# A change to a kernel

A Trainium2 kernel in Tile. Each change is traced through the code before it is run; then its result is given, and at the end why.

## The inputs

From the reference program:

~~~python
D_MODEL = 1024
BATCH = 1
SEQ = 512
DEPTH = 2
POOL_GROUPS = 4
POOL_WINDOWS = (2, 4, 8, 16)
POOL_WIDTH = 3 * D_MODEL // 8
POOL_GROUP_DIM = POOL_WIDTH // POOL_GROUPS
CONV_WIDTH = 3 * D_MODEL // 8
HEAD_DIM = 64
DIL_CONFIGS = ((128, 1), (512, 4), (2048, 16))
HEADS_PER_GROUP = 4
ATTN_HEADS = HEADS_PER_GROUP * len(DIL_CONFIGS)
ATTN_WIDTH = ATTN_HEADS * HEAD_DIM
ATTN_OUT_WIDTH = HEADS_PER_GROUP * HEAD_DIM
ROT_DIM = HEAD_DIM // 4
ROPE_THETA = 500000.0
QUERY_BLOCK = 128
N_BRANCHES = 3
IN_SPLITS = (POOL_WIDTH, CONV_WIDTH, CONV_WIDTH, CONV_WIDTH, ATTN_WIDTH, ATTN_WIDTH, ATTN_WIDTH, N_BRANCHES * D_MODEL)
IN_WIDTH = POOL_WIDTH + 3 * CONV_WIDTH + 3 * ATTN_WIDTH + N_BRANCHES * D_MODEL
MEM_LEN = 256
MEM_HEADS = 4
MEM_HEAD_DIM = D_MODEL // 8
MEM_WIDTH = MEM_HEADS * MEM_HEAD_DIM
D_FF = ((8 * D_MODEL // 3 + 127) // 128) * 128
CONV_K = 3
RMS_EPS = 1e-6
GRID_W = 64
CTX_LEN = 256
ROPE_THETA_2 = 10000.0
NORM_EPS = 1e-6
NEG_INF = -1e30
C_V = 64
def setup_inputs(seed=0):
    out = dict(first_inputs(seed))
    for name, value in second_inputs(seed + 1).items():
        if name != "x":
            out[name + "_2"] = value
    return out
def setup_inputs(seed=0):
    import zlib
    import numpy as np
    out = dict(_drawn_inputs(seed))
    spreads = {}
    factors = {'ada_b_2': 5.683,
     'norm_g_2': 3.206,
     'ab_sink_2': 64.0,
     'diff_lambda_2': 8.0,
     'diff_subln_g_2': 8.0,
     'mla_q_norm_g_2': 8.0,
     'mla_kv_norm_g_2': 7.593}
    for name, (base, spread) in spreads.items():
        noise = np.random.default_rng([zlib.crc32(name.encode()), seed]).standard_normal(out[name].shape)
        drawn = base * np.exp(spread * noise) if base else spread * noise
        out[name] = jnp.asarray(drawn.astype(out[name].dtype))
    for name, factor in factors.items():
        out[name] = (out[name] * factor).astype(out[name].dtype)
    return out
~~~

## The kernel

This version passes the check below. Parts that the changes do not touch are left out, as marked.

~~~python
import math
from contextlib import ExitStack
import numpy as np
import concourse.bass as bass
import concourse.tile as tile
from concourse import mybir
from concourse.masks import make_identity
from concourse._compat import with_exitstack
F32 = mybir.dt.float32
R = mybir.dt.float32r
BF = mybir.dt.bfloat16
I32 = mybir.dt.int32
AF = mybir.ActivationFunctionType
ALU = mybir.AluOpType
AX = mybir.AxisListType
PSUM = bass.MemoryType.PSUM
P = 128
S = 512
D = 1024
KC = D // P
DEPTH = 2
NF = 22
EPS = 1e-6
NEG = -1e30
NT = S // P
def f32(ap):
    return ap.bitcast(F32)
class Net:
    def __init__(self, tc, ctx, I, out):
        self.tc, self.nc, self.I, self.out = tc, tc.nc, I, out
        nc = self.nc
        e = ctx.enter_context
        self.const = e(tc.tile_pool(name="const", bufs=1))
        self.ps = e(tc.tile_pool(name="psum", bufs=4, space=PSUM))
        self.sm = e(tc.tile_pool(name="small", bufs=6))
        self.ident = self.const.tile([P, P], F32, name="ident")
        make_identity(nc, self.ident)
        self.identb = self.const.tile([P, P], BF, name="identb")
        nc.vector.tensor_copy(self.identb, self.ident)
        self.mhalf = self.const.tile([P, 8], F32, name="mhalf")
        nc.vector.memset(self.mhalf, -0.5)
    def psum(self):
        return self.ps.tile([P, 2, 512], F32, name="ps")
    def copy(self, out, in_, scale=1.0):
        return self.nc.scalar.activation(out, in_, AF.Copy, scale=scale)
    def sub(self, out, a, b):
        return self.nc.vector.tensor_tensor(out, a, b, op=ALU.subtract)
    def split(self, hi, lo, src):
        self.copy(hi, src)
        self.sub(lo, src, f32(hi))
    def wload(self, src):
        n = src.shape[1]
        raw = self.rawp.tile([P, 1024], F32, name="raw")
        hi = self.wp.tile([P, 1024], R, name="whi")
        lo = self.wp.tile([P, 1024], R, name="wlo")
        self.nc.sync.dma_start(raw[:, :n], src)
        self.split(hi[:, :n], lo[:, :n], raw[:, :n])
        return hi, lo
    def mm3(self, ps, l, r, first, last):
        mm = self.nc.tensor.matmul
        mm(ps, lhsT=l[0], rhs=r[0], start=first, stop=False)
        mm(ps, lhsT=l[0], rhs=r[1], start=False, stop=False)
        mm(ps, lhsT=l[1], rhs=r[0], start=False, stop=last)
    def gain(self, row):
        g = self.gp.tile([P, D], F32, name="g")
        self.nc.sync.dma_start(g, row.partition_broadcast(P))
        return g
    def rstd(self, ms, n=1):
        r = self.sm.tile([P, 8], F32, name="rstd")
        self.nc.gpsimd.tensor_scalar(r[:, :n], ms, 1.0, EPS, op0=ALU.mult, op1=ALU.add)
        self.nc.gpsimd.tensor_tensor(r[:, :n], r[:, :n], self.mhalf[:, :n], op=ALU.pow)
        return r[:, :n]
    def meansq(self, src, n=D):
        ms = self.sm.tile([P, 1], F32, name="ms")
        junk = self.t2.tile([P, D], BF, name="t2")
        self.nc.scalar.activation(junk[:, :n], src, AF.Square, scale=n ** -0.5, accum_out=ms)
        return ms
    def to_T(self, src, hT, t):
        ps = self.psum()
        for kc in range(KC):
            self.nc.tensor.transpose(ps[:, kc // 4, (kc % 4) * P : (kc % 4 + 1) * P], src[:, kc * P : (kc + 1) * P], self.ident)
        for h in range(2):
            v = ps[:, h].rearrange("p (k t) -> p k t", k=4)
            sl = (slice(None), slice(4 * h, 4 * h + 4), slice(t * P, (t + 1) * P))
            self.split(hT[0][sl], hT[1][sl], v)
    def prenorm(self, x, g, hT, t, shift=None):
        r = self.rstd(self.meansq(x))
        h = self.big.tile([P, D], F32, name="big")
        self.nc.vector.scalar_tensor_tensor(h, x, r, g, op0=ALU.mult, op1=ALU.mult)
        if shift is not None:
            self.nc.vector.tensor_tensor(h, h, shift, op=ALU.add)
        self.to_T(h, hT, t)
    def postnorm(self, x, y, g):
        r = self.rstd(self.meansq(y))
        yg = self.big.tile([P, D], F32, name="big")
        self.nc.vector.tensor_tensor(yg, y, g, op=ALU.mult)
        self.nc.vector.scalar_tensor_tensor(x, yg, r, x, op0=ALU.mult, op1=ALU.add)
    def new_hT(self, n=S):
        return (self.hp.tile([P, KC, n], R, name="hThi"), self.hp.tile([P, KC, n], R, name="hTlo"))
    def projT(self, ps, unit, hT, kcs, col=0, n=S, w=P, off=0, first=True, last=True):
        for i, kc in enumerate(kcs):
            c = off + i * col
            self.mm3(ps, (unit[0][:, c : c + w], unit[1][:, c : c + w]), (hT[0][:, kc, :n], hT[1][:, kc, :n]),
                     first and i == 0, last and i == len(kcs) - 1)
    def out_part(self, acts, wsrc, ntile, yps, first, last, epi):
        nc = self.nc
        units = [self.wload(w) for w in wsrc]
        for t in range(ntile):
# ... lines 109 to 117 left out
            elif first:
                yps[t] = self.u4.tile([P, D], F32, name="u4")
# ... lines 120 to 124 left out
    def setup1(self):
        nc, I = self.nc, self.I
        c = self.const
        self.x = []
        xv = I["x"].rearrange("(j b) d -> b j d", b=4)
        for b in range(4):
            t = c.tile([P, D], F32, name=f"x{b}")
            nc.sync.dma_start(t, xv[b])
            self.x.append(t)
    def rope1(self):
        nc, I = self.nc, self.I
        c = self.c1
        self.cos2 = c.tile([P, 4, 16], F32, name="cos2")
        self.sin2 = c.tile([P, 4, 16], F32, name="sin2")
        with self.tc.tile_pool(name="ropetmp", bufs=1) as tp:
            pi = tp.tile([P, 4], I32, name="pi")
            nc.sync.dma_start(pi, I["positions"].rearrange("o (p b) -> (o p) b", b=4))
            pf = tp.tile([P, 4], F32, name="pf")
            nc.vector.tensor_copy(pf, pi)
            inv = tp.tile([P, 8], F32, name="inv")
            nc.sync.dma_start(inv, I["inv_freq"].partition_broadcast(P))
            r = tp.tile([P, 4, 8], F32, name="r")
# ... lines 147 to 153 left out
            n = tp.tile([P, 4, 8], F32, name="n")
# ... lines 155 to 162 left out
            a = tp.tile([P, 4, 8], F32, name="a")
# ... lines 164 to 169 left out
    def consts1(self):
        nc, I, c = self.nc, self.I, self.c1
        self.mask0 = c.tile([P, 7 * P], BF, name="mask0")
        self.mask12 = c.tile([P, 2 * P], BF, name="mask12")
        with self.tc.tile_pool(name="masktmp", bufs=1) as tp:
            m = tp.tile([P, 9 * P], F32, name="m")
            nc.sync.dma_start(m, I["mask1"])
            nc.vector.tensor_copy(self.mask0, m[:, : 7 * P])
            nc.vector.tensor_copy(self.mask12, m[:, 7 * P :])
        self.poolc = c.tile([P, 3, 2, 17], F32, name="poolc")
        nc.sync.dma_start(self.poolc, I["poolc"])
    def tok_proj(self, hT, wsrc, ntile, n, evac, nk=KC):
        half = (ntile + 1) // 2
        pss = [self.psum() for _ in range(half)]
        for u in range((nk + 1) // 2):
            w = self.wload(wsrc[u])
            for k in range(min(2, nk - 2 * u)):
                kc = 2 * u + k
                for t in range(ntile):
                    self.mm3(pss[t // 2][:, t % 2, :n], (hT[0][:, kc, t * P : (t + 1) * P], hT[1][:, kc, t * P : (t + 1) * P]),
                             (w[0][:, k * n : k * n + n], w[1][:, k * n : k * n + n]), kc == 0, kc == nk - 1)
        for i, ps in enumerate(pss):
            evac(i, ps)
    def attn1(self, l, p, hT, oT):
        nc, I = self.nc, self.I
        W = I["w_qkv"]
        work = self.work
        sc = 64 ** -0.5
        vt = work.tile([P, 4, 384], F32, name="vt")
        toks = []
        for w in range(2):
            tok = work.tile([P, 4, 384], F32, name="tok")
            self.tok_proj(hT, W[l, p, w], 4, 384, lambda i, ps, tok=tok: self.copy(tok[:, 2 * i : 2 * i + 2], ps[:, :, :384]))
            U = tok.rearrange("p b (h d) -> p b h d", d=64)
            A = work.tile([P, 4, 6, 16], F32, name="ropeA")
            B = work.tile([P, 4, 6, 16], F32, name="ropeB")
# ... lines 206 to 212 left out
            toks.append(tok)
        self.tok_proj(hT, W[l, p, 2], 4, 384, lambda i, ps: self.copy(vt[:, 2 * i : 2 * i + 2], ps[:, :, :384]))
        T0, T12 = [], []
        for tok in toks:
            ps = self.psum()
            for b in range(4):
                nc.tensor.transpose(ps[:, 0, b * P : (b + 1) * P], tok[:, b, 0:P], self.ident)
            t0 = self.qk.tile([P, 2, 512], R, name="qk")
            self.split(t0[:, 0], t0[:, 1], ps[:, 0])
            T0.append(t0)
            ps = self.psum()
            for g in range(2):
                for b in range(4):
                    nc.tensor.transpose(ps[:, g, b * P : (b + 1) * P], tok[:, b, (g + 1) * P : (g + 2) * P], self.ident)
            t12 = self.qk.tile([P, 2, 512], F32, name="qk")
            nc.vector.tensor_copy(t12, ps)
            T12.append(t12)
        q0, k0 = T0
        q12, k12 = T12
        pso = self.psum()
        for half in range(2):
            PTs = [work.tile([P, 6, 256], F32, name="PT", bufs=2) for _ in range(2)]
            for b in (2 * half, 2 * half + 1):
                for hl in range(2):
                    rows = slice(64 * hl, 64 * hl + 64)
                    qs = slice(b * P, (b + 1) * P)
                    ps = self.psum()
                    self.mm3(ps[:, 0], (q0[rows, 0, qs], q0[rows, 1, qs]), (k0[rows, 0], k0[rows, 1]), True, False)
                    nc.tensor.matmul(ps[:, 0], lhsT=self.identb, rhs=self.mask0[:, (3 - b) * P : (7 - b) * P], start=False, stop=True)
                    for g in range(2):
# ... lines 243 to 247 left out
                    pt = self.psum()
                    for k in range(6):
                        nc.tensor.transpose(pt[:, k // 4, (k % 4) * P : (k % 4 + 1) * P], Pt[:, k * P : (k + 1) * P], self.ident)
                    dst = PTs[hl][:, :, (b % 2) * P : (b % 2 + 1) * P]
                    src = pt.rearrange("p a b -> p (a b)")[:, :768].rearrange("p (k q) -> p k q", k=6)
                    if hl:
                        self.copy(dst, src)
                    else:
                        nc.vector.tensor_copy(dst, src)
            mm = nc.tensor.matmul
# ... lines 258 to 268 left out
    def softmax(self, sv, n, scale, sink=None):
        nc = self.nc
        m = self.sm.tile([P, 1], F32, name="m")
        nc.vector.reduce_max(m, sv, axis=AX.X)
        nm = self.sm.tile([P, 1], F32, name="nm")
        nc.vector.tensor_scalar(nm, m, -scale, None, op0=ALU.mult)
        Pt = self.work.tile([P, 768], F32, name="P", bufs=2)
        den = self.sm.tile([P, 1], F32, name="den")
        nc.scalar.activation(Pt[:, :n], sv, AF.Exp, bias=nm, scale=scale, accum_out=den)
        nc.vector.reciprocal(den, den)
        nc.gpsimd.tensor_scalar(Pt[:, :n], Pt[:, :n], den, 1.0, op0=ALU.mult, op1=ALU.mult)
        return Pt
    def shifts(self, dst, src, k):
        if k in (1, 2):
            return [(dst[:, k:4, :], src[:, 0 : 4 - k, :]), (dst[:, 0:k, 1:], src[:, 4 - k : 4, : P - 1])]
        j = k // 4
        return [(dst[:, :, j:], src[:, :, : P - j])]
    def conv3(self, c, u, w):
        nc = self.nc
        nc.scalar.activation(c, u, AF.Identity, scale=w[:, 2:3])
        for k in (1, 2):
            for d, s in self.shifts(c, u, k):
                nc.vector.scalar_tensor_tensor(d, s, w[:, 2 - k : 3 - k], d, op0=ALU.mult, op1=ALU.add)
    def mix1(self, l):
        tc, nc, I = self.tc, self.nc, self.I
        with ExitStack() as ctx:
            e = ctx.enter_context
            self.wp = e(tc.tile_pool(name="w", bufs=4))
            self.gp = e(tc.tile_pool(name="g", bufs=2))
            self.u4 = e(tc.tile_pool(name="u4", bufs=8))
            self.t2 = e(tc.tile_pool(name="t2", bufs=7))
            work = e(tc.tile_pool(name="cw", bufs=1))
            g = self.gain(I["norm_mix_pre"][l])
            hT = self.new_hT()
            with tc.tile_pool(name="big", bufs=2) as self.big:
# ... lines 304 to 306 left out
            with tc.tile_pool(name="attn", bufs=1) as self.work, tc.tile_pool(name="qk", bufs=4) as self.qk:
                for p in range(2):
                    oT.append(self.u4.tile([P, 2, 512], R, name="u4"))
                    self.attn1(l, p, hT, oT[p])
            cw = work.tile([P, 3, 3], F32, name="cw")
            nc.sync.dma_start(cw, I["conv_b_w"][l])
            pscale = work.tile([P, 3], F32, name="pscale")
            nc.sync.dma_start(pscale, I["pool_scale"][l])
            bT = []
            for c in range(3):
# ... lines 317 to 319 left out
                bx = self.t2.tile([P, 4, P], F32, name="t2")
                self.copy(bx, ua[:, 0].rearrange("p (b j) -> p b j", b=4))
                u = self.t2.tile([P, 4, P], F32, name="t2")
                nc.vector.tensor_tensor(u, bx, ua[:, 1].rearrange("p (b j) -> p b j", b=4), op=ALU.mult)
                cv = self.t2.tile([P, 4, P], F32, name="t2")
# ... lines 325 to 329 left out
                t = self.u4.tile([P, 2, 512], R, name="u4")
# ... lines 331 to 333 left out
            for c in range(3):
                ps = self.psum()
                self.projT(ps[:, 0], self.wload(I["w_pool"][l, c]), hT, range(KC), col=P)
                u = self.t2.tile([P, 4, P], F32, name="t2")
                self.copy(u, ps[:, 0].rearrange("p (b j) -> p b j", b=4))
                cur, keep = u, []
                for i, k in enumerate((1, 2, 4, 8)[: c + 2]):
                    nxt = self.t2.tile([P, 4, P], F32, name="t2")
# ... lines 342 to 346 left out
                t = self.t2.tile([P, 4, P], F32, name="t2")
# ... lines 348 to 352 left out
                tt = self.u4.tile([P, 2, 512], R, name="u4")
# ... lines 354 to 359 left out
            for c in range(3):
# ... lines 361 to 364 left out
                t = self.u4.tile([P, 2, 512], R, name="u4")
                self.scaled_split(t, ps[:, 0], pscale[:, c : c + 1])
                aT.append(t)
            mp = e(tc.tile_pool(name="mT", bufs=KC))
            self.big = e(tc.tile_pool(name="big", bufs=2))
            mT = []
            for d in range(KC):
# ... lines 372 to 375 left out
                for br in range(3):
                    ps = self.psum()
                    self.projT(ps[:, 0], self.wload(I["w_gate"][l, br * KC + d]), hT, range(KC), col=P)
                    th = self.t2.tile([P, 512], F32, name="t2")
# ... lines 380 to 384 left out
                    n = self.t2.tile([P, 512], F32, name="t2")
# ... lines 386 to 389 left out
                t = mp.tile([P, 2, 512], R, name="mT")
# ... lines 391 to 400 left out
    def mem1(self, l):
        tc, nc, I = self.tc, self.nc, self.I
        with ExitStack() as ctx:
            e = ctx.enter_context
            self.wp = e(tc.tile_pool(name="w", bufs=5))
            self.gp = e(tc.tile_pool(name="g", bufs=2))
            self.u4 = e(tc.tile_pool(name="u4", bufs=8))
            self.t2 = e(tc.tile_pool(name="t2", bufs=2))
            self.big = e(tc.tile_pool(name="big", bufs=2))
            mp = e(tc.tile_pool(name="mem", bufs=1))
            g = self.gain(I["norm_memkv"][l])
            mT = (mp.tile([P, KC, 256], R, name="mThi"), mp.tile([P, KC, 256], R, name="mTlo"))
            for t in range(2):
                m = self.big.tile([P, D], F32, name="big")
                nc.sync.dma_start(m, I["mem"][t * P : (t + 1) * P])
                self.prenorm(m, g, mT, t)
            kT = mp.tile([P, 4, 2, 256], R, name="kT")
# ... lines 418 to 422 left out
            V = (mp.tile([P, 2, 512], R, name="Vhi"), mp.tile([P, 2, 512], R, name="Vlo"))
# ... lines 424 to 429 left out
            qT = [self.u4.tile([P, 2, 512], R, name="u4") for _ in range(4)]
            oT = [self.u4.tile([P, 2, 512], R, name="u4") for _ in range(4)]
            for half in range(2):
                cs = slice(half * 256, half * 256 + 256)
                PT = (mp.tile([P, 8, 256], R, name="PThi"), mp.tile([P, 8, 256], R, name="PTlo"))
# ... lines 435 to 439 left out
                for t in (2 * half, 2 * half + 1):
# ... lines 441 to 445 left out
                    Pt = self.big.tile([P, 4, 256], F32, name="big")
# ... lines 447 to 463 left out
    def softmax4(self, Pt, sv, scale, nsink=None, group=4):
        nc = self.nc
        m = self.sm.tile([P, 4], F32, name="m4")[:, :group]
        nc.vector.reduce_max(m, sv, axis=AX.X)
        nm = self.sm.tile([P, 4], F32, name="nm4")[:, :group]
        nc.vector.tensor_scalar(nm, m, -scale, None, op0=ALU.mult)
        if nsink is not None:
            nc.vector.tensor_tensor(nm, nm, nsink, op=ALU.min)
        den = self.sm.tile([P, 4], F32, name="den4")[:, :group]
        for h in range(group):
            nc.scalar.activation(Pt[:, h], sv[:, h], AF.Exp, bias=nm[:, h : h + 1], scale=scale, accum_out=den[:, h : h + 1])
        if nsink is not None:
            es = self.sm.tile([P, 4], F32, name="es4")[:, :group]
            nc.vector.tensor_tensor(es, nm, nsink, op=ALU.subtract)
            nc.scalar.activation(es, es, AF.Exp)
            nc.vector.tensor_tensor(den, den, es, op=ALU.add)
        nc.vector.reciprocal(den, den)
        for h in range(group):
            nc.gpsimd.tensor_scalar(Pt[:, h], Pt[:, h], den[:, h : h + 1], 1.0, op0=ALU.mult, op1=ALU.mult)
    def ffn1(self, l):
        tc, nc, I = self.tc, self.nc, self.I
        last_layer = l == DEPTH - 1
        with ExitStack() as ctx:
            e = ctx.enter_context
            self.wp = e(tc.tile_pool(name="w", bufs=6))
            self.gp = e(tc.tile_pool(name="g", bufs=2))
            self.u4 = e(tc.tile_pool(name="u4", bufs=10))
            self.t2 = e(tc.tile_pool(name="t2", bufs=6))
            self.big = e(tc.tile_pool(name="big", bufs=2))
            cp = e(tc.tile_pool(name="cw", bufs=1))
            cw = cp.tile([P, NF, 3], F32, name="cw")
# ... lines 495 to 507 left out
            for n in (5, 5, 5, 4, 3):
                acts = []
                for f in range(f0, f0 + n):
# ... lines 511 to 513 left out
                    c = self.t2.tile([P, 4, P], F32, name="t2")
# ... lines 515 to 517 left out
                    a = self.t2.tile([P, 512], F32, name="t2")
                    nc.vector.tensor_tensor(a, cf, ps[:, 1], op=ALU.mult)
                    t = self.u4.tile([P, 2, 512], R, name="u4")
# ... lines 521 to 531 left out
    def reorder(self):
        nc = self.nc
        d = self.dram.tile([S, D], F32, name="xd")
        for b in range(4):
            nc.sync.dma_start(d[b * P : (b + 1) * P], self.x[b])
        for t in range(4):
            for b in range(4):
                nc.sync.dma_start(self.x[t][32 * b : 32 * b + 32], d[b * P + 32 * t : b * P + 32 * t + 32])
    def scaled_split(self, t, ps, s):
        full = self.t2.tile([P, 512], F32, name="t2")
        self.nc.scalar.activation(full, ps, AF.Identity, scale=s)
        self.split(t[:, 0], t[:, 1], full)
    def ada_setup(self):
        nc, I = self.nc, self.I
        raw = self.const.tile([P, 2, KC], F32, name="craw")
        nc.sync.dma_start(raw[:, 0], I["c_2"].rearrange("o (k p) -> p (o k)", p=P))
        nc.sync.dma_start(raw[:, 1], I["c_ctx_2"].rearrange("(k p) -> p k", p=P))
        self.cT = self.const.tile([P, KC, 32], F32, name="cT")
        nc.gpsimd.memset(self.cT, 0.0)
        nc.scalar.activation(self.cT[:, :, 0:2].rearrange("p k r -> p r k"), raw, AF.Silu)
        self.ada = [self.dram.tile([2, 6 * D], F32, name=f"ada{l}") for l in range(DEPTH)]
    def ada_rows(self, l, pool):
        nc, I = self.nc, self.I
        W = I["ada_w_2"][l]
        bias = pool.tile([P, 3, 512], F32, name="adab")
# ... lines 557 to 561 left out
        for s in range(3):
            ps = self.psum()[:, 0]
            for kc in range(KC):
                for u in range(2):
                    raw = pool.tile([P, 1024], F32, name="adaw", bufs=3)
# ... lines 567 to 574 left out
    def ada_row(self, l, row, i):
        t = self.gp.tile([P, D], F32, name="g")
        self.nc.sync.dma_start(t, self.ada[l][row, i * D : (i + 1) * D].partition_broadcast(P))
        return t
    def mod_gain(self, l, gi, row, i):
        g = self.gain(self.I["norm_g_2"][l, gi])
        sc = self.ada_row(l, row, i + 1)
        self.nc.vector.scalar_tensor_tensor(g, sc, 1.0, g, op0=ALU.add, op1=ALU.mult)
        return g, self.ada_row(l, row, i)
    def gate_gain(self, l, gi, row, i):
        g = self.gain(self.I["norm_g_2"][l, gi])
        ga = self.ada_row(l, row, i)
        self.nc.vector.tensor_tensor(g, g, ga, op=ALU.mult)
        return g
    def setup2(self):
        nc, I = self.nc, self.I
        c = self.xcp
        self.xc = []
        for t in range(2):
            x = self.xcp.tile([P, D], F32, name=f"xc{t}")
# ... lines 595 to 597 left out
        for n, w in (("cos_ab", 64), ("sin_ab", 64), ("cos_c", 32), ("sin_c", 32)):
            t = c.tile([P, 4, w], F32, name=n)
            nc.sync.dma_start(t, I[n])
            self.tabs[n] = t
        self.mask2 = c.tile([P, 2 * P], BF, name="mask2")
        with self.tc.tile_pool(name="masktmp", bufs=1) as tp:
            m = tp.tile([P, 2 * P], F32, name="m")
            nc.sync.dma_start(m, I["mask2"])
            nc.vector.tensor_copy(self.mask2, m)
            lv = tp.tile([P, 2, 2, 64], F32, name="lv")
            nc.sync.dma_start(lv, I["diff_lambda_2"].rearrange("e r d -> (e r d)").partition_broadcast(P))
            pr = tp.tile([P, 2, 64], F32, name="pr")
            nc.vector.tensor_tensor(pr, lv[:, :, 0], lv[:, :, 1], op=ALU.mult)
            e2 = tp.tile([P, 2], F32, name="e2")
            nc.vector.reduce_sum(e2, pr, axis=AX.X)
            nc.scalar.activation(e2, e2, AF.Exp)
            self.nlam = c.tile([P, 1], F32, name="nlam")
# ... lines 615 to 617 left out
        self.sink = c.tile([P, 8], F32, name="sink")
        nc.sync.dma_start(self.sink, I["ab_sink_2"].rearrange("e h -> (e h)").partition_broadcast(P))
        self.nsink = c.tile([P, 8], F32, name="nsink")
        nc.vector.tensor_scalar(self.nsink, self.sink, -1.0, None, op0=ALU.mult)
        self.subln = c.tile([P, P], F32, name="subln")
        nc.sync.dma_start(self.subln, I["diff_subln_g_2"].rearrange("e d -> (e d)").partition_broadcast(P))
        nc.vector.tensor_scalar(self.subln, self.subln, 1.0 - lam_init, None, op0=ALU.mult)
    def rope2(self, U, cos, sin, nh, dim):
        nc = self.nc
        q = dim // 4
        A = self.work.tile([P, 4, 64], F32, name="ropeA", bufs=1)[:, :nh, :dim]
        B = self.work.tile([P, 4, 64], F32, name="ropeB", bufs=1)[:, :nh, :dim]
# ... lines 630 to 637 left out
    def transposed(self, tok, col, ntile, pool, name, w=P):
        ps = self.psum().rearrange("p a b -> p (a b)")
        for t in range(ntile):
            self.nc.tensor.transpose(ps[:w, t * P : (t + 1) * P], tok[:, t, col : col + w], self.ident)
        r = pool.tile([P, 2, ntile * P], R, name=name)
        self.split(r[:w, 0], r[:w, 1], ps[:w, : ntile * P])
        return r
    def ab_proj(self, hT, i):
        tok = self.work.tile([P, 6, 256], F32, name="tok")
        v = self.work.tile([P, 6, P], F32, name="v", bufs=2)
        def evac(i, ps):
            self.copy(tok[:, 2 * i : 2 * i + 2], ps[:, :, 0:256])
            self.nc.vector.tensor_copy(v[:, 2 * i : 2 * i + 2], ps[:, :, 256:384])
        self.tok_proj(hT, self.I["ab_w_in_2"][i], 6, 384, evac)
        for t in range(4):
            self.rope2(tok[:, t].rearrange("p (h d) -> p h d", d=64), self.tabs["cos_ab"][:, t], self.tabs["sin_ab"][:, t], 4, 64)
        return tok, v
    def probs(self, sv, n, scale, sink=None):
        nc = self.nc
        m = self.sm.tile([P, 1], F32, name="m")
        nc.vector.reduce_max(m, sv, axis=AX.X)
        nm = self.sm.tile([P, 1], F32, name="nm")
        nc.vector.tensor_scalar(nm, m, -scale, None, op0=ALU.mult)
        if sink is not None:
            nc.vector.tensor_tensor(nm, nm, self.nsink[:, sink : sink + 1], op=ALU.min)
        Pt = self.work.tile([P, 1024], F32, name="P", bufs=3)[:, :n]
        den = self.sm.tile([P, 1], F32, name="den")
        nc.scalar.activation(Pt, sv, AF.Exp, bias=nm, scale=scale, accum_out=den)
        if sink is not None:
            es = self.sm.tile([P, 1], F32, name="es")
            nc.scalar.activation(es, self.sink[:, sink : sink + 1], AF.Exp, bias=nm)
            nc.vector.tensor_tensor(den, den, es, op=ALU.add)
        nc.vector.reciprocal(den, den)
        return Pt, den
    def norm_probs(self, Pt, r):
        self.nc.gpsimd.tensor_scalar(Pt, Pt, r, 1.0, op0=ALU.mult, op1=ALU.mult)
    def transposed_probs(self, Pt, nk, dst, eng):
        pt = self.psum().rearrange("p a b -> p (a b)")
        for k in range(nk):
            self.nc.tensor.transpose(pt[:, k * P : (k + 1) * P], Pt[:, k * P : (k + 1) * P], self.ident)
        src = pt[:, : nk * P].rearrange("p (k q) -> p k q", k=nk)
        if eng:
            self.copy(dst, src)
        else:
            self.nc.vector.tensor_copy(dst, src)
    def diff_head(self, h, hT, oB):
        nc, work = self.nc, self.work
        tok, v = self.ab_proj(hT, h)
# ... lines 686 to 688 left out
        for t in range(6):
            q = slice(t * P, (t + 1) * P)
            nk = 6 if t < 4 else 2
            Ps = []
            pc = None
            for m in range(2):
                rows = slice(64 * m, 64 * m + 64)
                ql = (qT[rows, 0, q], qT[rows, 1, q])
                ps = self.psum()
                if t < 4:
                    self.mm3(ps[:, 0], ql, (kT[rows, 0, :512], kT[rows, 1, :512]), True, True)
                    self.mm3(ps[:, 1, :256], ql, (kT[rows, 0, 512:], kT[rows, 1, 512:]), True, True)
                    sv = ps.rearrange("p a b -> p (a b)")[:, :768]
                else:
                    self.mm3(ps[:, 0, :256], ql, (kT[rows, 0, 512:], kT[rows, 1, 512:]), True, True)
                    sv = ps[:, 0, :256]
                Ps.append(self.probs(sv, nk * P, sc))
            (p1, r1), (p2, r2) = Ps
            self.norm_probs(p1, r1)
            nc.vector.tensor_tensor(r2, r2, self.nlam, op=ALU.mult)
            nc.vector.scalar_tensor_tensor(p1, p2, r2, p1, op0=ALU.mult, op1=ALU.add)
            PT = work.tile([P, 6, P], F32, name="PTA", bufs=2)
# ... lines 711 to 714 left out
            ms = self.sm.tile([P, 1], F32, name="ms")
            junk = self.t2.tile([P, D], BF, name="t2")[:, :P]
# ... lines 717 to 719 left out
    def window_heads(self, hT, oT_of):
        nc, work = self.nc, self.work
        sc = 64 ** -0.5
        tok, kk = self.ab_proj(hT, 4)
# ... lines 724 to 727 left out
        tok, v = self.ab_proj(hT, 5)
# ... lines 729 to 731 left out
        for t in range(4):
            q = slice(t * P, (t + 1) * P)
            k0, k1 = max(t - 1, 0), min(t + 2, 4)
            nl = k1 - k0
            nk = nl + 2
            for gp in range(2):
                PTs = []
                for kv in range(2):
                    rows = slice(64 * kv, 64 * kv + 64)
                    PT = work.tile([P, 5, 2, P], F32, name="PTA", bufs=2)
                    for gi in range(2):
                        qT = qs[2 * gp + gi]
                        ql = (qT[rows, 0, q], qT[rows, 1, q])
                        ps = self.psum()
                        c0 = 512 - nl * P
                        self.mm3(ps[:, 0, c0:], ql, (kT[rows, 0, k0 * P : k1 * P], kT[rows, 1, k0 * P : k1 * P]), True, False)
                        if t > 0:
                            mm(ps[:, 0, c0 : c0 + P], lhsT=self.identb, rhs=self.mask2[:, 0:P], start=False, stop=t == 3)
                        if t < 3:
                            mm(ps[:, 0, 512 - P :], lhsT=self.identb, rhs=self.mask2[:, P:], start=False, stop=True)
                        self.mm3(ps[:, 1, :256], ql, (kT[rows, 0, 512:], kT[rows, 1, 512:]), True, True)
                        Pt, r = self.probs(ps.rearrange("p a b -> p (a b)")[:, c0:768], nk * P, sc, sink=4 * kv + 2 * gp + gi)
                        self.norm_probs(Pt, r)
                        self.transposed_probs(Pt, nk, PT[:, :nk, gi], kv)
                    PTs.append(PT)
                o = self.psum()[:, 0, :256]
                for k in range(nk):
                    kt = k0 + k if k < nl else 4 + k - nl
                    for kv in range(2):
                        mm(o[64 * kv : 64 * kv + 64], lhsT=v[:, kt, 64 * kv : 64 * kv + 64], rhs=PTs[kv][:, k].rearrange("p g q -> p (g q)"),
                           start=k == 0, stop=k == nk - 1)
                ov = o.rearrange("p (g q) -> p g q", g=2)
                gs = slice(2 * gp, 2 * gp + 2)
                self.split(oT[0][:, gs, q], oT[1][:, gs, q], ov)
        for t in range(4, 6):
            q = slice(t * P, (t + 1) * P)
            PTs = []
            for kv in range(2):
                rows = slice(64 * kv, 64 * kv + 64)
                ps = self.psum()
                sv = ps.rearrange("p a (b k) -> p (a b) k", b=2)
                for g in range(4):
                    self.mm3(sv[:, g], (qs[g][rows, 0, q], qs[g][rows, 1, q]), (kT[rows, 0, 512:], kT[rows, 1, 512:]), True, True)
                Pt = work.tile([P, 1024], F32, name="P", bufs=3).rearrange("p (g k) -> p g k", g=4)
                self.softmax4(Pt, sv, sc, nsink=self.nsink[:, 4 * kv : 4 * kv + 4])
                pt = self.psum()
                for k in range(2):
                    for g in range(4):
                        nc.tensor.transpose(pt[:, k, g * P : (g + 1) * P], Pt[:, g, k * P : (k + 1) * P], self.ident)
                PT = work.tile([P, 2, 512], F32, name="PTA", bufs=2)
                self.copy(PT, pt)
                PTs.append(PT)
            o = self.psum()[:, 0]
            for k in range(2):
# ... lines 786 to 789 left out
    def mix_ab(self):
        tc, nc, I = self.tc, self.nc, self.I
        xs = self.x + self.xc
        with ExitStack() as ctx:
            e = ctx.enter_context
            self.t2 = e(tc.tile_pool(name="t2", bufs=2))
            hT = self.new_hT(768)
            with tc.tile_pool(name="g", bufs=4) as self.gp, tc.tile_pool(name="big", bufs=2) as self.big:
# ... lines 798 to 801 left out
            with ExitStack() as c2:
                e = c2.enter_context
                self.wp = e(tc.tile_pool(name="w", bufs=4))
                self.qk = e(tc.tile_pool(name="qk", bufs=5))
                self.work = e(tc.tile_pool(name="attn", bufs=1))
                oB = self.work.tile([P, 4, 6, P], F32, name="oB")
# ... lines 808 to 817 left out
            self.wp = e(tc.tile_pool(name="w", bufs=5))
            self.u4 = e(tc.tile_pool(name="u4", bufs=6))
            self.gp = e(tc.tile_pool(name="g", bufs=3))
            self.big = e(tc.tile_pool(name="big", bufs=2))
            self.b2_out(0, 1, 2, [(oT[0][:, k], oT[1][:, k]) for k in range(KC)], I["ab_w_out_2"], xs)
    def b2_out(self, l, gi, i, acts, W, xs):
        gx = self.gate_gain(l, gi, 0, i)
        gc = self.gate_gain(l, gi, 1, i) if len(xs) > 4 else None
        Wo = W.rearrange("(k p) d -> k p d", p=P)
        yps = {}
        for part in range(2):
            ks = range(4 * part, 4 * part + 4)
            self.out_part([acts[k] for k in ks], [Wo[k] for k in ks], len(xs), yps, part == 0, part == 1,
                          lambda t, y: self.postnorm(xs[t], y, gx if t < 4 else gc))
    def ffn2(self, l, xs, w, parts, nact):
        tc, nc, I = self.tc, self.nc, self.I
        nt = len(xs)
        with ExitStack() as ctx:
            e = ctx.enter_context
            self.t2 = e(tc.tile_pool(name="t2", bufs=2))
            hT = self.new_hT(nt * P)
            self.big = e(tc.tile_pool(name="big", bufs=2))
            with tc.tile_pool(name="g", bufs=4) as self.gp:
# ... lines 841 to 844 left out
            self.wp = e(tc.tile_pool(name="w", bufs=w))
            self.gp = e(tc.tile_pool(name="g", bufs=2))
            self.u4 = e(tc.tile_pool(name="y", bufs=nt))
            ap = e(tc.tile_pool(name="act", bufs=nact))
            sp = e(tc.tile_pool(name="sp", bufs=2 if nt > 4 else 3))
# ... lines 850 to 854 left out
            for n in parts:
                acts = []
                for f in range(f0, f0 + n):
# ... lines 858 to 864 left out
                    s = sp.tile([P, nt * P], F32, name="s")
# ... lines 866 to 870 left out
                    a = ap.tile([P, 2, nt * P], R, name="a")
# ... lines 872 to 878 left out
    def mla_latents(self, hx, hc, lat):
        nc, I = self.nc, self.I
        work = self.work
        gq = work.tile([P, 384], F32, name="gq")
        nc.sync.dma_start(gq, I["mla_q_norm_g_2"].rearrange("e d -> (e d)").partition_broadcast(P))
        gk = work.tile([P, 256], F32, name="gk")
        nc.sync.dma_start(gk, I["mla_kv_norm_g_2"].rearrange("e d -> (e d)").partition_broadcast(P))
        qlT = (lat.tile([P, 3, 512], R, name="qlhi"), lat.tile([P, 3, 512], R, name="qllo"))
        klT = (lat.tile([P, 2, 768], R, name="klhi"), lat.tile([P, 2, 768], R, name="kllo"))
        krs = work.tile([P, 6, 96], F32, name="krs")
        nc.gpsimd.memset(krs, 0.0)
        def norm_T(src, n, g, dst, t):
            r = self.rstd(self.meansq(src, n))
            tok = work.tile([P, 384], F32, name="lat", bufs=2)[:, :n]
            nc.vector.scalar_tensor_tensor(tok, src, r, g, op0=ALU.mult, op1=ALU.mult)
            ps = self.psum()[:, 0]
            for c in range(n // P):
                nc.tensor.transpose(ps[:, c * P : (c + 1) * P], tok[:, c * P : (c + 1) * P], self.ident)
            q = slice(t * P, (t + 1) * P)
            self.split(dst[0][:, :, q], dst[1][:, :, q], ps[:, :n].rearrange("p (c q) -> p c q", c=n // P))
        def kv_evac(t0):
            def f(i, ps):
                for j in range(2):
                    t = t0 + 2 * i + j
                    nc.vector.tensor_copy(krs[:, t, 64:96], ps[:, j, 256:288])
                    if t < 4:
                        self.rope2(krs[:, t : t + 1, 64:96], self.tabs["cos_c"][:, t], self.tabs["sin_c"][:, t], 1, 32)
                    norm_T(ps[:, j, :256], 256, gk, klT, t)
            return f
        def q_evac(i, ps):
            for j in range(2):
                norm_T(ps[:, j, :384], 384, gq, qlT, 2 * i + j)
# ... lines 911 to 913 left out
        ps = self.psum().rearrange("p a b -> p (a b)")
        for t in range(6):
            nc.tensor.transpose(ps[:96, t * P : (t + 1) * P], krs[:, t], self.ident)
        kr = (lat.tile([P, 768], R, name="krhi"), lat.tile([P, 768], R, name="krlo"))
        self.split(kr[0][64:96], kr[1][64:96], ps[64:96, :768])
        return qlT, klT, kr
    def mix_mla(self):
        tc, nc, I = self.tc, self.nc, self.I
        mm = nc.tensor.matmul
        sc = 96 ** -0.5
        with ExitStack() as ctx:
            e = ctx.enter_context
            lat = e(tc.tile_pool(name="lat", bufs=1))
            with ExitStack() as c2:
                e = c2.enter_context
                self.t2 = e(tc.tile_pool(name="t2", bufs=2))
                hp = e(tc.tile_pool(name="hT1", bufs=1))
                hx = (hp.tile([P, KC, 512], R, name="hxhi"), hp.tile([P, KC, 512], R, name="hxlo"))
                hc = (hp.tile([P, KC, 256], R, name="hchi"), hp.tile([P, KC, 256], R, name="hclo"))
                with tc.tile_pool(name="g", bufs=4) as self.gp, tc.tile_pool(name="big", bufs=2) as self.big:
# ... lines 934 to 939 left out
                self.wp = e(tc.tile_pool(name="w", bufs=4))
                self.work = e(tc.tile_pool(name="latw", bufs=1))
# ... lines 942 to 944 left out
            with ExitStack() as c2:
                e = c2.enter_context
                self.wp = e(tc.tile_pool(name="w", bufs=3))
                self.work = work = e(tc.tile_pool(name="attn", bufs=1))
                qp = e(tc.tile_pool(name="q", bufs=4))
                kTs = []
                for i in range(2):
                    kT = (work.tile([P, 2, 768], R, name=f"kThi{i}"), work.tile([P, 2, 768], R, name=f"kTlo{i}"))
# ... lines 953 to 956 left out
                for grp in range(4):
                    tok = work.tile([P, 4, 384], F32, name="tok")
# ... lines 959 to 964 left out
                    v = work.tile([P, 6, 256], F32, name="v")
# ... lines 966 to 973 left out
                    for pr in range(2):
# ... lines 975 to 982 left out
                        for half in range(2):
                            PTs = []
                            for h in range(2):
                                qT = qTs[2 * pr + h]
                                PT = work.tile([P, 6, 256], F32, name="PT", bufs=2)
                                for tt in range(2):
                                    t = 2 * half + tt
                                    q = slice(t * P, (t + 1) * P)
                                    ql = (qT[:96, 0, q], qT[:96, 1, q])
                                    ps = self.psum()
                                    self.mm3(ps[:, 0], ql, (kT[0][:96, h, :512], kT[1][:96, h, :512]), True, True)
                                    self.mm3(ps[:, 1, :256], ql, (kT[0][:96, h, 512:], kT[1][:96, h, 512:]), True, True)
                                    Pt, r = self.probs(ps.rearrange("p a b -> p (a b)")[:, :768], 768, sc)
                                    self.norm_probs(Pt, r)
                                    self.transposed_probs(Pt, 6, PT[:, :, tt * P : (tt + 1) * P], h)
                                PTs.append(PT)
                            o = self.psum()[:, 0, :256]
                            for k in range(6):
# ... lines 1001 to 1007 left out
            self.t2 = e(tc.tile_pool(name="t2", bufs=2))
            self.wp = e(tc.tile_pool(name="w", bufs=5))
            self.u4 = e(tc.tile_pool(name="u4", bufs=6))
            self.gp = e(tc.tile_pool(name="g", bufs=3))
            self.big = e(tc.tile_pool(name="big", bufs=2))
            self.b2_out(1, 1, 2, [(oT[0][:, k], oT[1][:, k]) for k in range(KC)], I["mla_w_out_2"][0], self.x)
    def run(self, ctx, stop=None):
        tc = self.tc
        e = ctx.enter_context
        self.rawp = e(tc.tile_pool(name="raw", bufs=3))
        self.dram = e(tc.tile_pool(name="dram", bufs=1, space=bass.MemoryType.DRAM))
        self.setup1()
        self.ada_setup()
        with tc.tile_pool(name="const1", bufs=1) as self.c1, tc.tile_pool(name="hT", bufs=1) as self.hp:
# ... lines 1022 to 1028 left out
        with tc.tile_pool(name="xc", bufs=1) as self.xcp:
            self.setup2()
            with tc.tile_pool(name="hT", bufs=1) as self.hp:
# ... lines 1032 to 1037 left out
            with tc.tile_pool(name="hT", bufs=1) as self.hp:
# ... lines 1039 to 1043 left out
    def dump2(self):
        for t in range(4):
            ov = self.out[t * P : (t + 1) * P].rearrange("(j b) d -> b j d", b=4)
            for b in range(4):
                self.nc.sync.dma_start(ov[b], self.x[t][32 * b : 32 * b + 32])
    def dump1(self):
        ov = self.out.rearrange("(j b) d -> b j d", b=4)
        for b in range(4):
            self.nc.sync.dma_start(ov[b], self.x[b])
def _units(W, n):
    K, N = W.shape
    return W.reshape(K // P, P, N // n, n).transpose(2, 1, 0, 3).reshape(N // n, P, K // P * n)
def _pairs(W):
    K, N = W.shape
    return W.reshape(K // 256, 2, P, N).transpose(0, 2, 1, 3).reshape(K // 256, P, 2 * N)
def layout(inp):
    st = lambda f: np.stack([f(l) for l in range(DEPTH)])
    A = {}
# ... lines 1062 to 1075 left out
    def qkv(l):
        ps = []
        for p in range(2):
            for i in (4, 5, 6):
                w = col(l, i)
                ps.append(_pairs(np.concatenate([w[:, (4 * g + 2 * p) * 64 : (4 * g + 2 * p) * 64 + P] for g in range(3)], 1)))
        return np.stack(ps).reshape(2, 3, 4, P, 768)
# ... lines 1083 to 1089 left out
    def poolw(l):
        full = np.zeros((384, 384), np.float32)
        for g in range(4):
            full[96 * g : 96 * g + 96, 96 * g : 96 * g + 96] = inp["pool_w"][l, g]
        t = full.reshape(3, P, 3, P)
        return np.concatenate([t[k, :, c] for k, c in ((0, 0), (1, 0), (0, 1), (1, 1), (2, 1), (1, 2), (2, 2))], 1)
# ... lines 1096 to 1143 left out
    tok = 4 * np.arange(4)[None, :] + np.arange(4)[:, None]
# ... lines 1145 to 1153 left out
def build(nc, arrays, stop=None):
    I = {k: nc.dram_tensor(f"in_{k}_dram", a.shape, mybir.dt.from_np(a.dtype), kind="ExternalInput").ap() for k, a in arrays.items()}
    out = nc.dram_tensor("out_0_dram", (S, D), F32, kind="ExternalOutput").ap()
    with tile.TileContext(nc) as tc, ExitStack() as ctx:
        Net(tc, ctx, I, out).run(ctx, stop)
def kernel(**inputs):
    import concourse.bacc as _bacc
    from concourse.bass_utils import run_bass_kernel_spmd as _run
    arrays = layout({k: np.asarray(v) for k, v in inputs.items()})
    nc = _bacc.Bacc("TRN2", target_bir_lowering=False, num_devices=1)
    build(nc, arrays)
    r = _run(nc, [{f"in_{k}_dram": a for k, a in arrays.items()}], core_ids=[0])
    return r.results[0]["out_0_dram"].reshape(1, S, D)
~~~

## The check

Each version is built for the chip and then run in the instruction-level simulator with its race detector on. The run must end, and the outputs must be finite and agree with the reference within bounds. A version can fail by a data race, a semaphore race, a deadlock, NaN or inf, wrong values, a read of memory that it has not written, or a refusal by the build. The simulator fills memory that was never written with NaN and refuses most reads of bytes that still belong to an earlier tile. Tile gives a tile its slot at its first write; tiles of one tag take their slots in the order in which the code first writes them, while other ready work may be reordered; a deadlock over slots is found when the kernel is built.

## Change 1, to the kernel above

~~~diff
--- before.py
+++ after.py
@@ -25,13 +25,17 @@
 NT = S // P
 def f32(ap):
     return ap.bitcast(F32)
+class _Tag:
+    def __init__(self, pool, bufs):
+        self.pool, self.bufs = pool, bufs
+    def tile(self, shape, dtype, name):
+        return self.pool.tile(shape, dtype, name=name, bufs=self.bufs)
 class Net:
     def __init__(self, tc, ctx, I, out):
         self.tc, self.nc, self.I, self.out = tc, tc.nc, I, out
         nc = self.nc
         e = ctx.enter_context
         self.const = e(tc.tile_pool(name="const", bufs=1))
-        self.ps = e(tc.tile_pool(name="psum", bufs=4, space=PSUM))
         self.sm = e(tc.tile_pool(name="small", bufs=6))
         self.ident = self.const.tile([P, P], F32, name="ident")
         make_identity(nc, self.ident)
@@ -39,8 +43,14 @@
         nc.vector.tensor_copy(self.identb, self.ident)
         self.mhalf = self.const.tile([P, 8], F32, name="mhalf")
         nc.vector.memset(self.mhalf, -0.5)
-    def psum(self):
-        return self.ps.tile([P, 2, 512], F32, name="ps")
+    def psum(self, tag="ps"):
+        tag = tag if tag in self.pools else "ps"
+        return self.pools[tag].tile([P, 2, 512], F32, name=tag)
+    def psum_pools(self, ctx, **bufs):
+        pool = ctx.enter_context(self.tc.tile_pool(name="psum", bufs=1, space=PSUM))
+        self.pools = {}
+        for tag, n in bufs.items():
+            self.pools[tag] = _Tag(pool, n)
     def copy(self, out, in_, scale=1.0):
         return self.nc.scalar.activation(out, in_, AF.Copy, scale=scale)
     def sub(self, out, a, b):
@@ -179,16 +189,15 @@
         self.poolc = c.tile([P, 3, 2, 17], F32, name="poolc")
         nc.sync.dma_start(self.poolc, I["poolc"])
     def tok_proj(self, hT, wsrc, ntile, n, evac, nk=KC):
-        half = (ntile + 1) // 2
-        pss = [self.psum() for _ in range(half)]
-        for u in range((nk + 1) // 2):
-            w = self.wload(wsrc[u])
-            for k in range(min(2, nk - 2 * u)):
-                kc = 2 * u + k
-                for t in range(ntile):
-                    self.mm3(pss[t // 2][:, t % 2, :n], (hT[0][:, kc, t * P : (t + 1) * P], hT[1][:, kc, t * P : (t + 1) * P]),
+        ws = [self.wload(wsrc[u]) for u in range((nk + 1) // 2)]
+        for i in range((ntile + 1) // 2):
+            ps = self.psum()
+            for kc in range(nk):
+                w, k = ws[kc // 2], kc % 2
+                for j in range(min(2, ntile - 2 * i)):
+                    t = 2 * i + j
+                    self.mm3(ps[:, j, :n], (hT[0][:, kc, t * P : (t + 1) * P], hT[1][:, kc, t * P : (t + 1) * P]),
                              (w[0][:, k * n : k * n + n], w[1][:, k * n : k * n + n]), kc == 0, kc == nk - 1)
-        for i, ps in enumerate(pss):
             evac(i, ps)
     def attn1(self, l, p, hT, oT):
         nc, I = self.nc, self.I
@@ -236,7 +245,7 @@
                 for hl in range(2):
                     rows = slice(64 * hl, 64 * hl + 64)
                     qs = slice(b * P, (b + 1) * P)
-                    ps = self.psum()
+                    ps = self.psum("S")
                     self.mm3(ps[:, 0], (q0[rows, 0, qs], q0[rows, 1, qs]), (k0[rows, 0], k0[rows, 1]), True, False)
                     nc.tensor.matmul(ps[:, 0], lhsT=self.identb, rhs=self.mask0[:, (3 - b) * P : (7 - b) * P], start=False, stop=True)
                     for g in range(2):
@@ -245,7 +254,7 @@
                         nc.tensor.matmul(o, lhsT=self.identb, rhs=self.mask12[:, g * P : (g + 1) * P], start=False, stop=True)
                     sv = ps.rearrange("p a b -> p (a b)")[:, :768]
                     Pt = self.softmax(sv, 768, sc)
-                    pt = self.psum()
+                    pt = self.psum("T")
                     for k in range(6):
                         nc.tensor.transpose(pt[:, k // 4, (k % 4) * P : (k % 4 + 1) * P], Pt[:, k * P : (k + 1) * P], self.ident)
                     dst = PTs[hl][:, :, (b % 2) * P : (b % 2 + 1) * P]
@@ -672,7 +681,7 @@
     def norm_probs(self, Pt, r):
         self.nc.gpsimd.tensor_scalar(Pt, Pt, r, 1.0, op0=ALU.mult, op1=ALU.mult)
     def transposed_probs(self, Pt, nk, dst, eng):
-        pt = self.psum().rearrange("p a b -> p (a b)")
+        pt = self.psum("T").rearrange("p a b -> p (a b)")
         for k in range(nk):
             self.nc.tensor.transpose(pt[:, k * P : (k + 1) * P], Pt[:, k * P : (k + 1) * P], self.ident)
         src = pt[:, : nk * P].rearrange("p (k q) -> p k q", k=nk)
@@ -694,7 +703,7 @@
             for m in range(2):
                 rows = slice(64 * m, 64 * m + 64)
                 ql = (qT[rows, 0, q], qT[rows, 1, q])
-                ps = self.psum()
+                ps = self.psum("S")
                 if t < 4:
                     self.mm3(ps[:, 0], ql, (kT[rows, 0, :512], kT[rows, 1, :512]), True, True)
                     self.mm3(ps[:, 1, :256], ql, (kT[rows, 0, 512:], kT[rows, 1, 512:]), True, True)
@@ -742,7 +751,7 @@
                     for gi in range(2):
                         qT = qs[2 * gp + gi]
                         ql = (qT[rows, 0, q], qT[rows, 1, q])
-                        ps = self.psum()
+                        ps = self.psum("S")
                         c0 = 512 - nl * P
                         self.mm3(ps[:, 0, c0:], ql, (kT[rows, 0, k0 * P : k1 * P], kT[rows, 1, k0 * P : k1 * P]), True, False)
                         if t > 0:
@@ -768,13 +777,13 @@
             PTs = []
             for kv in range(2):
                 rows = slice(64 * kv, 64 * kv + 64)
-                ps = self.psum()
+                ps = self.psum("S")
                 sv = ps.rearrange("p a (b k) -> p (a b) k", b=2)
                 for g in range(4):
                     self.mm3(sv[:, g], (qs[g][rows, 0, q], qs[g][rows, 1, q]), (kT[rows, 0, 512:], kT[rows, 1, 512:]), True, True)
                 Pt = work.tile([P, 1024], F32, name="P", bufs=3).rearrange("p (g k) -> p g k", g=4)
                 self.softmax4(Pt, sv, sc, nsink=self.nsink[:, 4 * kv : 4 * kv + 4])
-                pt = self.psum()
+                pt = self.psum("T")
                 for k in range(2):
                     for g in range(4):
                         nc.tensor.transpose(pt[:, k, g * P : (g + 1) * P], Pt[:, g, k * P : (k + 1) * P], self.ident)
@@ -989,7 +998,7 @@
                                     t = 2 * half + tt
                                     q = slice(t * P, (t + 1) * P)
                                     ql = (qT[:96, 0, q], qT[:96, 1, q])
-                                    ps = self.psum()
+                                    ps = self.psum("S")
                                     self.mm3(ps[:, 0], ql, (kT[0][:96, h, :512], kT[1][:96, h, :512]), True, True)
                                     self.mm3(ps[:, 1, :256], ql, (kT[0][:96, h, 512:], kT[1][:96, h, 512:]), True, True)
                                     Pt, r = self.probs(ps.rearrange("p a b -> p (a b)")[:, :768], 768, sc)
@@ -1015,6 +1024,7 @@
         tc = self.tc
         e = ctx.enter_context
         self.rawp = e(tc.tile_pool(name="raw", bufs=3))
+        self.psum_pools(ctx, S=2, T=1, ps=1)
         self.dram = e(tc.tile_pool(name="dram", bufs=1, space=bass.MemoryType.DRAM))
         self.setup1()
         self.ada_setup()
~~~

### Trace

1. Hunks in order.
 - `_Tag`: a wrapper whose `tile` forwards `bufs` per tag.
 - `__init__`: `self.ps` (bufs=4) is removed.
 - `psum(tag)` and `psum_pools`: one PSUM pool, tags chosen by name.
 - `tok_proj`: all weight units are loaded first, then one PSUM tile per pair of token tiles, evacuated at once.
 - `attn1`: scores use tag S, the transposes of `Pt` use tag T.
 - `transposed_probs`: T. `diff_head`: S. `window_heads`: S and T. `mix_mla`: S.
 - `run`: `psum_pools(ctx, S=2, T=1, ps=1)`.

2. PSUM space. `[P, 2, 512]` fp32 is 4096 bytes per partition, or 2 banks. S takes 4 banks, T takes 2 and ps takes 2, which makes 8. The Trainium skill's PSUM page gives 8 banks of 2 KiB per partition. The old pool took 4 × 2 = 8. Exactly full, and it fits.

3. Names. Is `self.pools` set before the first `psum()`? `__init__` prints no `psum()` call. `run` calls `psum_pools` before `setup1` and `ada_setup`, and `ada_rows` needs `self.ada`, which `ada_setup` makes. `bufs=` on `pool.tile` is a form already used (`name="PT", bufs=2` in a bufs=1 pool). `name=tag` gives three distinct tags. The pool is entered on the outer `ctx`, after `rawp` and before `dram`, so it outlives every caller.

4. `tok_proj` arithmetic. For nk=8, `ws` holds 4 units; kc=0 uses ws[0] with k=0, kc=5 uses ws[2] with k=1, kc=7 uses ws[3] with k=1. For nk=3 it holds 2 units and kc=2 uses ws[1] with k=0. The old pairing was kc = 2u + k, so the columns are the same. ntile=4 gives i=0,1; ntile=6 gives i=0,1,2; ntile=2 gives i=0. Each evac receives the i it received before.

5. Accumulation groups. j=0 writes bank 0 of the tile and j=1 writes bank 1. Each opens with start at kc=0 and stops at kc=nk-1. The two groups are open together, but in different banks. The PSUM page says the first matmul clears written bits over its own bank only, so neither clears the other's. With n=384 a row is 1536 bytes, inside one bank.

6. Weight slots. Four `whi` and four `wlo` tiles now live together. `mix1` has w bufs=4, `mix_ab` has 4, the latent phase of `mix_mla` has 4 and `mem1` has 5. The fourth unit takes the fourth slot, so matmuls of kc=6,7 can run. `raw` has 3 slots; each raw tile is freed by its own `split`, which needs no matmul, so the fourth load waits only for that. A following projection's first unit waits for the last pair's matmuls, which depend on nothing later.

7. The attention phase of `mix_mla` has w bufs=3. The queries come from `qlT`, with 3 chunks, so a `tok_proj` there needs 2 units; `klT` has 2 chunks, so 1 unit. Those calls are in lines left out, so whether another unit is held around them is not printed. One held unit would still make 3.

8. `attn1` under ps=1. The `ps` of each transpose group is written, then read by `split` or `tensor_copy`, before the next is written. `pso = self.psum()` is taken before the halves, but the printed loop then uses only S and T. A score tile in S is released by the Exp in `softmax`; `pt` in T is released by the copy to `dst`. No printed code writes a second "ps" tile while `pso` is open. Lines 258 to 268 are left out.

9. `diff_head`: at t=0, m=0 takes one S slot and m=1 the other. `probs` reads each to its Exp and returns an SBUF `Pt`, so at t=1 both slots free without T or ps. `window_heads`: S, then T, per gi; `o` under ps is first written after all four copies. In the second loop one S tile is read by `softmax4` and one T tile by `self.copy(PT, pt)`. `mix_mla` has the same shape with `o` in ps. No S release waits for a later S tile.

10. `mla_latents` nests. `kv_evac` receives the outer ps tile, and `norm_T` calls `self.psum()` under the same tag with one slot. For i=0 the ps order is outer0, inner(j=0), inner(j=1), outer1. The transposes of inner(j=0) wait for outer0's release, yet outer0 is still read by the j=1 trip. Is that a cycle?

11. Outer0's remaining reads are `tensor_copy(krs[:, t, 64:96], ps[:, 1, 256:288])`, the Square in `meansq`, and the `scalar_tensor_tensor` into `tok`. They need slots of small tags (bufs=6), a `t2` slot (2), and a second `lat` slot (`bufs=2`). The first `lat` slot is held by j=0's `tok`, waiting for its transposes; the second is free. None of these reads takes data from inner(j=0). `rope2` at j=1 uses `ropeA`/`ropeB` with bufs=1, freed by j=0's rope, which touches no PSUM.

12. Can they be placed ahead of j=0's `split` on ScalarE and VectorE? That split is not ready until the transposes exist, and other ready work may be reordered past it. So j=1's reads go first, outer0 is released, inner(j=0) takes the slot, its split frees it, then inner(j=1).

13. Could outer1 take the slot ahead of inner(j=0)? That would be fatal: its reads would need `lat` slots held by both i=0 toks. First writes within one tag follow code order, so inner(j=0) and inner(j=1) precede outer1. By outer1's evac both toks have been transposed and freed. `q_evac` has the same form: two toks, two slots. For 6 tiles split as t0=0 and t0=4 or otherwise, each pair repeats this pattern.

14. Other single-slot users. `to_T` reads both halves before another ps tile is written. `transposed` does the same. In `ab_proj` the evac reads the tile into `tok` and `v` only. `ada_rows` holds one ps tile per s. The ps uses in `mix1`, `mem1`, `ffn1`, `ffn2` and `out_part` are partly or fully left out; printed fragments (`ua[:, 0]`, `ua[:, 1]`, `ps[:, 1]`) show tiles read after being filled.

15. Races. Tags, slot counts and the order of weight loads, matmuls and evacuations change; Tile makes the waits between accessors of a slot. No GpSimd or DMA operand moves to PSUM, and operand shapes are unchanged.

16. Weighing. No certain fault was found. The riskiest access is the nested ps tile in `norm_T` with one slot; it closes on `name="lat", bufs=2` together with code-order first writes and j=1's reads being independent of j=0's transposes. A deadlock there, or in an unprinted nested ps use, is the leading alternative. The forecast is a pass.

Verdict before the run: it passes the check (chance of passing: 77 in 100).

### Result

The version deadlocked.

~~~text
DeadlockException: Deadlock detected!
Tile whi_556 (needed by I-559, InstActivation from kernel.py::55) is waiting for a slot of tag 'whi' (without tag= or offset=, a tile's tag is its name) of pool 'w' (bufs=4); all of that tag's slots are held by whi_414, whi_420, whi_426, whi_432.
Tile raw_573 (needed by I-576, InstDMACopy from kernel.py::66) is waiting for a slot of tag 'raw' (without tag= or offset=, a tile's tag is its name) of pool 'raw' (bufs=3); all of that tag's slots are held by raw_555, raw_561, raw_567.
Tile ps_487 (needed by I-488, InstMatmult from kernel.py::71) is waiting for a slot of tag 'ps' (without tag= or offset=, a tile's tag is its name) of pool 'psum' (bufs=1); all of that tag's slots are held by ps_437.
Tile tok_412 (needed by I-486, InstActivation from kernel.py::55) is waiting for a slot of tag 'tok' (without tag= or offset=, a tile's tag is its name) of pool 'attn' (bufs=1); all of that tag's slots are held by tok_269.
If the tiles on a line above must be live at the same time, raise bufs= for their tag or give some of them another tag.
  line 1174, in kernel: build(nc, arrays)
  line 1167, in build: with tile.TileContext(nc) as tc, ExitStack() as ctx:
~~~

## Trying a fix

In `attn1` the message closes a loop. `tok_412`, the second trip's `tok`, waits for its `attn` slot (bufs=1), held by `tok_269` from the first trip. Its writer I-486 is the evacuation copy that would release `ps_437`, so `ps_487`, the next pair of that trip, cannot start. The four held `whi` tiles wait for that pair, and the value projection's `whi_556` and `raw_573` queue behind them. `tok_269` is released only by the transposes under `for tok in toks:`, whose ps tiles come later in code order. Four ps slots left two for the value projection and the transposes; `ps=1` in `psum_pools` leaves none. A repair must transpose each `tok` before the next projection's first ps write. Moving the transposes does that without the 6144 bytes per partition of a second `tok`.

~~~diff
--- before.py
+++ after.py
@@ -206,5 +206,5 @@
         sc = 64 ** -0.5
         vt = work.tile([P, 4, 384], F32, name="vt")
-        toks = []
+        T0, T12 = [], []
         for w in range(2):
             tok = work.tile([P, 4, 384], F32, name="tok")
@@ -220,8 +220,4 @@
                 tt(B[:, b, :, 8:16], U[:, b, :, 0:8], self.sin2[:, b, 8:16].unsqueeze(1).to_broadcast([P, 6, 8]), op=ALU.mult)
                 tt(U[:, b, :, 0:16], A[:, b], B[:, b], op=ALU.add)
-            toks.append(tok)
-        self.tok_proj(hT, W[l, p, 2], 4, 384, lambda i, ps: self.copy(vt[:, 2 * i : 2 * i + 2], ps[:, :, :384]))
-        T0, T12 = [], []
-        for tok in toks:
             ps = self.psum()
             for b in range(4):
@@ -237,4 +233,5 @@
             nc.vector.tensor_copy(t12, ps)
             T12.append(t12)
+        self.tok_proj(hT, W[l, p, 2], 4, 384, lambda i, ps: self.copy(vt[:, 2 * i : 2 * i + 2], ps[:, :, :384]))
         q0, k0 = T0
         q12, k12 = T12
~~~

Each `tok` is now projected, transposed into two `qk` tiles and freed before the next projection writes ps, so one slot serves them in code order. The value projection follows, before `pso`. The `qk` order and count stay at four, and no memory is added. The remaining risk is a second deadlock that this one hid: the nested ps tile of `norm_T`, or a left-out use that holds two ps tiles. A pass is more likely than not. Chance of passing: 77 in 100.

The patched version passed the check.

The run confirms that transposing each `tok` inside the loop removes the deadlock with `S=2, T=1, ps=1` kept; the patched version was not run on a chip. The patch cures the fault and gives up only the second projection's place ahead of the first `tok`'s transposes and the value projection's place ahead of all of them. "A repair must transpose each `tok`" is too strong: a second `tok` slot would also break the loop, if SBUF has room.

## Why change 1 failed

The deciding rule is Tile's: tiles of one tag are first written in code order. Where a PSUM tag has one slot, the readers that free a bufs=1 target's slot must therefore need no tile of that tag that comes later in that order than the tile whose evacuation waits for the slot. The kernel before the change had such later tiles too; the spare PSUM slots, which the later tiles could take, protected it.

On a chip. The build stops while the instructions are being ordered, so no program exists and nothing reaches a chip.

The trace in hindsight. Step 8 went wrong. It checked that each transpose `ps` is read before the next is written, and where `pso` is taken, but never asked how the second `tok = work.tile([P, 4, 384], F32, name="tok")` gets a slot. The printed `name="attn", bufs=1`, `toks.append(tok)` and the V `tok_proj` before `for tok in toks:` were enough to raise that question.

Step 6 is false too: it says the last pair's matmuls "depend on nothing later". With one `ps` slot they wait for the first pair's evacuation, and through it for later transposes. The same step says that a raw tile's `split` "needs no matmul", but the split writes a `whi` slot that earlier matmuls must free: in the message `raw_573` waits behind `raw_555`, whose split waits for `whi_556`.

Step 13 applied the very rule needed, code-order first writes against slots of the evacuation's target, but only to `lat`, which has two slots. The nested `norm_T` use that step 16 ranked riskiest stands unchanged in the patched version, so it was no fault. The space, arithmetic and bank counts of steps 2, 4 and 5 hold.

To carry over. When a PSUM tag shrinks to fewer slots, or evacuation moves inside a loop, check for every evacuation that its target tile's slot can be freed without a later tile of that same PSUM tag that cannot get a slot while the evacuation waits, especially where a bufs=1 target is kept in a list and read after the loop.
